# A change to a kernel

A Trainium2 kernel in Tile for eight cores. Each change is traced through the code before it is run; then its result is given, and at the end why.

## The inputs

From the reference program:

~~~python
D_MODEL = 1024
BATCH = 1
SEQ = 1024
DEPTH = 1
MIX_WIDTH = D_MODEL
POOL_CH = D_MODEL // 4
POOL_GROUPS = 4
POOL_GROUP_DIM = POOL_CH // POOL_GROUPS
POOL_WINDOWS = (2, 4, 8, 16)
CONV_CH = D_MODEL // 4
DW_CONV_LEN = 31
MEM_TOKENS = 256
MEM_HEADS = 4
MEM_CH = D_MODEL // 2
MEM_HEAD_DIM = MEM_CH // MEM_HEADS
IN_PROJ_WIDTH = POOL_CH + 2 * CONV_CH + MEM_CH
N_EXPERTS = 64
TOP_K = 8
EXPERT_DIM = D_MODEL // 4
SHARED_DIM = D_MODEL // 4
ROUTED_SCALE = 2.5
MOE_BLOCK = 128
LN_EPS = 1e-5
DEEPNORM_ALPHA = float((2 * DEPTH) ** 0.25)
DEEPNORM_BETA = float((8 * DEPTH) ** -0.25)
kernel_name = "hymba_pool_conformer_memattn_moe_deepnorm"
_drawn_inputs = setup_float32
def setup_float32(seed: int = 0) -> dict:
    key = jax.random.key(0)
    ks = jax.random.split(key, 26)
    f32 = jnp.float32
    nrm = lambda k, shape, scale: jax.random.normal(k, shape, f32) * scale
    L = DEPTH
    return {
        "x": nrm(ks[0], (BATCH, SEQ, D_MODEL), 1.0),
        "mem": nrm(ks[1], (BATCH, MEM_TOKENS, D_MODEL), 1.0),
        "w_in": nrm(ks[2], (L, D_MODEL, IN_PROJ_WIDTH), D_MODEL ** -0.5),
        "w_pool": nrm(ks[3], (L, POOL_GROUPS, POOL_GROUP_DIM, POOL_GROUP_DIM), POOL_GROUP_DIM ** -0.5),
        "pool_scale": 1.0 + nrm(ks[4], (L, POOL_CH), 0.02),
        "w_dw": nrm(ks[5], (L, DW_CONV_LEN, CONV_CH), DW_CONV_LEN ** -0.5),
        "b_dw": nrm(ks[6], (L, CONV_CH), 0.02),
        "conv_norm_g": 1.0 + nrm(ks[7], (L, CONV_CH), 0.02),
        "conv_norm_b": nrm(ks[8], (L, CONV_CH), 0.02),
        "w_kv": nrm(ks[9], (L, D_MODEL, 2 * MEM_CH), D_MODEL ** -0.5),
        "w_out": nrm(ks[10], (L, MIX_WIDTH, D_MODEL), MIX_WIDTH ** -0.5 * DEEPNORM_BETA),
        "ln1_g": 1.0 + nrm(ks[11], (L, D_MODEL), 0.02),
        "ln1_b": nrm(ks[12], (L, D_MODEL), 0.02),
        "w_router": nrm(ks[13], (L, D_MODEL, N_EXPERTS), D_MODEL ** -0.5),
        "router_bias": nrm(ks[14], (L, N_EXPERTS), 0.01),
        "w_gate": nrm(ks[15], (L, N_EXPERTS, D_MODEL, EXPERT_DIM), D_MODEL ** -0.5),
        "w_up": nrm(ks[16], (L, N_EXPERTS, D_MODEL, EXPERT_DIM), D_MODEL ** -0.5),
        "w_down": nrm(ks[17], (L, N_EXPERTS, EXPERT_DIM, D_MODEL), EXPERT_DIM ** -0.5 * DEEPNORM_BETA),
        "w_gate_sh": nrm(ks[18], (L, D_MODEL, SHARED_DIM), D_MODEL ** -0.5),
        "w_up_sh": nrm(ks[19], (L, D_MODEL, SHARED_DIM), D_MODEL ** -0.5),
        "w_down_sh": nrm(ks[20], (L, SHARED_DIM, D_MODEL), SHARED_DIM ** -0.5 * DEEPNORM_BETA),
        "ln2_g": 1.0 + nrm(ks[21], (L, D_MODEL), 0.02),
        "ln2_b": nrm(ks[22], (L, D_MODEL), 0.02),
        "mem_norm_g": 1.0 + nrm(ks[23], (D_MODEL,), 0.02),
        "mem_norm_b": nrm(ks[24], (D_MODEL,), 0.02),
    }
def setup_float32(seed=0):
    import zlib
    import numpy as np
    out = dict(_drawn_inputs(seed))
    spreads = {}
    factors = {'pool_scale': 10.256,
     'b_dw': 3.132,
     'conv_norm_g': 12.042,
     'conv_norm_b': 11.91,
     'ln2_g': 20.662,
     'ln2_b': 21.341,
     'mem_norm_g': 8.0,
     'mem_norm_b': 10.68}
    for name, (base, spread) in spreads.items():
        noise = np.random.default_rng([zlib.crc32(name.encode()), seed]).standard_normal(out[name].shape)
        drawn = base * np.exp(spread * noise) if base else spread * noise
        out[name] = __import__('jax').numpy.asarray(drawn.astype(out[name].dtype))
    for name, factor in factors.items():
        out[name] = (out[name] * factor).astype(out[name].dtype)
    return out
def setup_inputs():
    return {k: jnp.asarray(v).astype(jnp.bfloat16) for k, v in setup_float32(0).items()}
~~~

## The kernel

This version passes the check below. Parts that the changes do not touch are left out, as marked.

~~~python
import numpy as np
import ml_dtypes
import concourse.bass as bass
from concourse import mybir
F32 = mybir.dt.float32
F16 = mybir.dt.float16
BF = mybir.dt.bfloat16
U32 = mybir.dt.uint32
I32 = mybir.dt.int32
ALU = mybir.AluOpType
ACTF = mybir.ActivationFunctionType
AX = mybir.AxisListType
ALL8 = ("core_a", "core_b", "hbm")
# ... lines 14 to 31 stand in the diff
        t0 = 128 * c
        for g, w in enumerate((2, 4, 8, 16)):
            lo = w // 2
            hi = w - 1 - lo
            for t in range(128):
                a, b = max(t0 + t - lo, 0), min(t0 + t + hi + 1, 1024)
                for s in range(a, b):
# ... lines 39 to 42 left out
                    elif r < 0:
                        p16[c, r + 16, 512 + g * 128 + t] = v
                    else:
                        p16[c, r - 128 + 16, 512 + g * 128 + t] = v
        for j in range(8):
            p16[c, 8 * c + j, 1024 + j] = 1.0
        p32[c, 0:16, 0] = 0.0 if c == 0 else 1.0
# ... lines 50 to 55 stand in the diff
    return c16, p16, p32, cbf
def kernel(tc, ins, outs):
    nc = tc.nc
    x, mem = ins["x"], ins["mem"]
    out = outs[0]
    V, S, G, T, SP = nc.vector, nc.scalar, nc.gpsimd, nc.tensor, nc.sync
# ... lines 62 to 66 left out
    pid = SP.partition_id()
    from contextlib import ExitStack
    with ExitStack() as es:
        dram = es.enter_context(tc.tile_pool(name="dram", bufs=1, space=bass.MemoryType.DRAM))
        cp = es.enter_context(tc.sbuf_pool(name="cp", bufs=1))
        wp = es.enter_context(tc.sbuf_pool(name="wp", bufs=1))
        pt = es.enter_context(tc.psum_pool(name="pt", bufs=2))
        pm = es.enter_context(tc.psum_pool(name="pm", bufs=3))
        pa = es.enter_context(tc.psum_pool(name="pa", bufs=3))
        def PT(shape, dt=F16):
            return pt.tile(shape, dt, name="t", tag="t")
        def PM(shape, dt=F32):
            return pm.tile(shape, dt, name="m", tag="m")
# ... lines 80 to 102 stand in the diff
        V.memset(pw[:], -0.5)
# ... lines 104 to 115 stand in the diff
            cng = ap.tile([128, 256], BF, name="cng")
            cnb = ap.tile([128, 256], BF, name="cnb")
            wpl = ap.tile([128, 2, 128], BF, name="wpl")
            ln1g = ap.tile([128, 1024], BF, name="ln1g")
            ln1b = ap.tile([128, 1024], BF, name="ln1b")
            wr = ap.tile([128, 8, 64], BF, name="wr")
            rb = ap.tile([128, 64], BF, name="rb")
            V.memset(vecs[:], 0.0)
            V.memset(wpl[:], 0.0)
            SP.dma_start(out=cbf[:], in_=cbfd[:, :])
            SP.dma_start(out=mem_sb[:], in_=mem[0].rearrange("(t p) d -> p t d", p=128))
            SP.dma_start(out=vecs[0:8, :], in_=ins["mem_norm_g"][:].rearrange("(k p) -> k p", p=128))
            SP.dma_start(out=vecs[8:16, :], in_=ins["mem_norm_b"][:].rearrange("(k p) -> k p", p=128))
            SP.dma_start(out=vecs[16:18, :], in_=ins["pool_scale"][0].rearrange("(k p) -> k p", p=128))
            SP.dma_start(out=wkv[:], in_=ins["w_kv"][0].rearrange("(k p) c -> p k c", p=128))
            SP.dma_start(out=wdw[:], in_=ins["w_dw"][0])
            SP.dma_start(out=x_sb[:], in_=x[0, bass.ds(pid * 128, 128), :])
            SP.dma_start(out=xh[0:16, :], in_=x[0, bass.ds((pid * 128 + 1008) % 1024, 16), :])
            SP.dma_start(out=xh[16:32, :], in_=x[0, bass.ds((pid * 128 + 128) % 1024, 16), :])
            SP.dma_start(out=p32[:], in_=p32d[bass.ds(pid, 1), :, :].rearrange("o p f -> p (o f)"))
            SP.dma_start(out=c16[:], in_=c16d[:, :])
            win_v = ins["w_in"][0].rearrange("(k p) c -> p k c", p=128)
            SP.dma_start(out=win[:, :, 256:768], in_=win_v[:, :, 256:768])
            SP.dma_start(out=win[:, :, 0:256], in_=win_v[:, :, 0:256])
            SP.dma_start(out=win[:, :, 768:1280], in_=win_v[:, :, 768:1280])
            SP.dma_start(out=p16[:], in_=p16d[bass.ds(pid, 1), :, :].rearrange("o p f -> p (o f)"))
            SP.dma_start(out=bdw[:], in_=ins["b_dw"][0:1, :])
            for g in range(4):
                r0 = 64 * (g % 2)
                SP.dma_start(out=wpl[r0:r0 + 64, g // 2, r0:r0 + 64], in_=ins["w_pool"][0, g])
            SP.dma_start(out=cng[:], in_=ins["conv_norm_g"][0:1, :].to_broadcast([128, 256]))
            SP.dma_start(out=cnb[:], in_=ins["conv_norm_b"][0:1, :].to_broadcast([128, 256]))
            SP.dma_start(out=wout[:], in_=ins["w_out"][0].rearrange("(k p) c -> p k c", p=128))
            SP.dma_start(out=ln1g[:], in_=ins["ln1_g"][0:1, :].to_broadcast([128, 1024]))
            SP.dma_start(out=ln1b[:], in_=ins["ln1_b"][0:1, :].to_broadcast([128, 1024]))
            SP.dma_start(out=wr[:], in_=ins["w_router"][0].rearrange("(k p) c -> p k c", p=128))
            SP.dma_start(out=rb[:], in_=ins["router_bias"][0:1, :].to_broadcast([128, 64]))
# ... lines 153 to 160 stand in the diff
            def load_expert(ev, wgt, wdt):
# ... lines 162 to 177 stand in the diff
                    for t in range(2):
                        T.transpose(ps[:, k, 128 * t:128 * t + 128],
# ... lines 180 to 188 stand in the diff
            st = PM([128, 512])
            for k in range(8):
                T.matmul(st[:, 0:256], onesbf, memT[:, k, :], start=(k == 0), stop=(k == 7))
            for k in range(8):
                T.matmul(st[:, 256:512], onesbf, sq[:, k, :], start=(k == 0), stop=(k == 7))
            cb = PM([128, 2])
            for k in range(8):
                T.matmul(cb[:, 0:1], gwh[:, k, :], onesbf[:, 0:1], start=(k == 0), stop=False)
            for k in range(8):
                T.matmul(cb[:, 0:1], gwl[:, k, :], onesbf[:, 0:1], start=False, stop=(k == 7))
            for k in range(8):
                T.matmul(cb[:, 1:2], wkv[:, k, :], vT[:, 8 + k:9 + k], start=(k == 0), stop=(k == 7))
            kvp = PM([128, 256])
            for k in range(8):
# ... lines 203 to 230 stand in the diff
            ps = PT([128, 8, 128], BF)
            for k in range(8):
                T.transpose(ps[:, k, :], x_sb[:, k * 128:(k + 1) * 128], ibf)
            V.tensor_copy(xT[:, :, 16:144], ps[:])
            ps = PT([128, 8, 32], BF)
            for k in range(8):
                T.transpose(ps[:, k, :], xh[:, k * 128:(k + 1) * 128], ibf[0:32, 0:32])
            V.tensor_copy(xT[:, :, 0:16], ps[:, :, 0:16])
            V.tensor_copy(xT[:, :, 144:160], ps[:, :, 16:32])
            S.copy(xhT[:], ps[:])
            wps = PT([128, 2, 32], BF)
            for ct in range(2):
# ... lines 243 to 249 stand in the diff
            glu = ap.tile([128, 2, 160], F16, name="glu")
            for ct in range(2):
                va = PM([128, 160])
                vg = PM([128, 160])
                for k in range(8):
                    T.matmul(vg[:], win[:, k, 512 + ct * 128:640 + ct * 128], xT[:, k, :], start=(k == 0), stop=(k == 7))
                for k in range(8):
                    T.matmul(va[:], win[:, k, 256 + ct * 128:384 + ct * 128], xT[:, k, :], start=(k == 0), stop=(k == 7))
                th = ap.tile([128, 160], F32, name="th", tag="th", bufs=2)
                S.activation(th[:], vg[:], ACTF.Tanh, scale=0.5)
                V.scalar_tensor_tensor(glu[:, ct, :], th[:], 1.0, va[:], ALU.add, ALU.mult)
            cv = PA([128, 256])
            for ct in range(2):
                o = cv[:, ct * 128:(ct + 1) * 128]
                T.matmul(o, onesbf[0:1, :], bdw[:, ct * 128:(ct + 1) * 128], start=True, stop=False)
                for k in range(31):
                    T.matmul(o, glu[:, ct, k + 1:k + 129], diag[:, ct, k, :], start=False, stop=(k == 30))
            mxT = ap.tile([128, 8, 128], F16, name="mxT")
            def ln_stats(src_list, name):
                st6 = ap.tile([128, len(src_list), 6], F32, name="st6" + name)
                mv = ap.tile([128, 4], F32, name="mv" + name)
                for i, s_ in enumerate(src_list):
                    V.bn_stats(st6[:, i, :], s_)
                V.bn_aggr(mv[:, 0:2], st6[:].rearrange("p a b -> p (a b)"))
                V.tensor_scalar(mv[:, 2:3], mv[:, 1:2], EPS, None, ALU.add)
# ... lines 275 to 284 stand in the diff
            ps = PT([128, 2, 128])
            for ct in range(2):
                T.transpose(ps[:, ct, :], yc[:, ct * 128:(ct + 1) * 128], ident)
            V.tensor_scalar(mxT[:, 2:4, :], ps[:], 0.5, None, ALU.mult)
            uo = ap.tile([128, 256], F16, name="uo")
            uh = ap.tile([32, 256], F16, name="uh")
            up = PM([128, 256])
            for k in range(8):
                T.matmul(up[:], xT[:, k, 16:144], win[:, k, 0:256], start=(k == 0), stop=(k == 7))
            S.copy(uo[:], up[:])
            up2 = PM([32, 256])
            for k in range(8):
                T.matmul(up2[:], xhT[:, k, :], win[:, k, 0:256], start=(k == 0), stop=(k == 7))
            S.copy(uh[:], up2[:])
            dps = PM([128, 4, 128])
# ... lines 300 to 303 left out
            dT = ap.tile([128, 2, 128], F16, name="dT")
            for g in range(4):
                r0 = 64 * (g % 2)
                S.copy(dT[r0:r0 + 64, g // 2, :], dps[r0:r0 + 64, g, :])
            yp = PM([128, 2, 128])
            for c in range(2):
                T.matmul(yp[:, c, :], wpl[:, c, :], dT[:, c, :], start=True, stop=True)
            for c in range(2):
                V.tensor_scalar(mxT[:, c, :], yp[:, c, :], vT[:, 16 + c:17 + c], None, ALU.mult)
            qps = PM([128, 4, 128])
            for h in range(4):
                for k in range(8):
                    T.matmul(qps[:, h, :], win[:, k, 768 + h * 128:896 + h * 128], xT[:, k, 16:144], start=(k == 0), stop=(k == 7))
            qh = ap.tile([128, 4, 128], F16, name="qh")
# ... lines 318 to 324 stand in the diff
                    T.transpose(ps[:, 2 * h + t, :], kvg[:, 4 + h, 128 * t:128 * t + 128], ident)
            V.tensor_copy(vsb[:], ps[:].rearrange("p (h t) d -> p h t d", h=4))
            sc_ = 128.0 ** -0.5
# ... lines 328 to 336 stand in the diff
                    h = 2 * hp + hh
                    o = sp_[:, hh, :]
                    T.matmul(o, qh[:, h, :], kvg[:, h, 0:256], start=True, stop=False)
                    T.matmul(o, qh[:, h, :], kvg[:, h, 256:512], start=False, stop=False)
                    T.matmul(o, ql[:, h, :], kvg[:, h, 0:256], start=False, stop=True)
                V.tensor_reduce(nm[:, 2 * hp:2 * hp + 2], sp_[:], AX.X, ALU.max)
                V.tensor_scalar(nm[:, 2 * hp:2 * hp + 2], nm[:, 2 * hp:2 * hp + 2], -sc_, None, ALU.mult)
                for hh in range(2):
                    h = 2 * hp + hh
                    S.activation(pe[:, h, :], sp_[:, hh, :], ACTF.Exp, bias=nm[:, h:h + 1], scale=sc_, accum_out=den[:, h:h + 1])
                V.reciprocal(rden[:, 2 * hp:2 * hp + 2], den[:, 2 * hp:2 * hp + 2])
                for hh in range(2):
                    h = 2 * hp + hh
                    V.tensor_scalar(pn[:, h, :], pe[:, h, :], rden[:, h:h + 1], None, ALU.mult)
                ps = PT([128, 4, 128])
                for hh in range(2):
                    for t in range(2):
                        T.transpose(ps[:, 2 * hh + t, :], pn[:, 2 * hp + hh, 128 * t:128 * t + 128], ident)
                V.tensor_copy(pTs[:, 2 * hp:2 * hp + 2], ps[:].rearrange("p (h t) d -> p h t d", h=2))
            ops = PM([128, 4, 128])
            for h in range(4):
# ... lines 358 to 364 stand in the diff
                    T.matmul(mp[:], mxT[:, c, :], wout[:, c, n * 512:(n + 1) * 512], start=(c == 0), stop=(c == 7))
                V.scalar_tensor_tensor(r1[:, n * 512:(n + 1) * 512], x_sb[:, n * 512:(n + 1) * 512], ALPHA, mp[:], ALU.mult, ALU.add)
# ... lines 367 to 419 stand in the diff
            P1 = bp.tile([64, 1024], F16, name="P1")
# ... lines 421 to 519 stand in the diff
                inc = cc.remote_dma_broadcast_einops(rec[:], part[0:1024, :], remote_sem=cc.sems[0], rearrange="R (S p) f -> S p R f")
                cc.wait_inc(cc.sems[0], inc, acquire=[rec[:]])
            r2 = fp.tile([128, 1024], F32, name="r2")
            for n in range(2):
                f = PA([128, 512])
# ... lines 525 to 528 left out
                V.scalar_tensor_tensor(r2[:, n * 512:(n + 1) * 512], x1[:, n * 512:(n + 1) * 512], ALPHA, f[:], ALU.mult, ALU.add)
# ... lines 530 to 534 left out
            V.tensor_scalar(mv[:, 2:3], mv[:, 1:2], EPS, None, ALU.add)
            rstd_of(mv[:, 3:4], mv[:, 2:3], 1)
# ... lines 537 to 540 left out
            with tc.collective(replica_groups=GROUPS, shared_outs=[oall[:]], sems=1) as cc:
                inc = cc.remote_dma_broadcast_einops(oall[:], ob[:], remote_sem=cc.sems[0], repeat="R p f -> S p R f")
                cc.wait_inc(cc.sems[0], inc, acquire=[oall[:]])
            SP.dma_start(out=out[0].rearrange("(r p) f -> p r f", p=128), in_=oall[:])
~~~

## The check

Each version is built for the chip and then run in the instruction-level simulator with its race detector on. The run must end, and the outputs must be finite and agree with the reference within bounds. A version can fail by a data race, a semaphore race, a deadlock, NaN or inf, wrong values, a read of memory that it has not written, or a refusal by the build. The simulator fills memory that was never written with NaN and refuses most reads of bytes that still belong to an earlier tile. Tile gives a tile its slot at its first write; tiles of one tag take their slots in the order in which the code first writes them, while other ready work may be reordered; a deadlock over slots is found when the kernel is built. The race detector takes semaphore waits and drains, with what follows from them, as order. Queue order serves between TensorE's matmuls and transposes, except in the row-tile case below; on another engine it does not order a compute instruction's write after an earlier compute instruction's read, whatever the distance. It also counts as data races, when nothing orders them, two engines on one PSUM bank and 32-partition quadrant, reads included; two matmuls from different row tiles of one tiling mode into one bank and quadrant; and two Pool instructions in which different Q7 cores both read or both write the same 16 partitions, the cores being counted from each operand's start partition. A wait on an engine's compute instruction covers its earlier compute instructions. Most reads of SBUF or PSUM bytes last written under another tensor's name are refused, padding included.

## Change 1, to the kernel above

~~~diff
--- before.py
+++ after.py
@@ -14,18 +14,22 @@
 GROUPS = [list(range(8))]
 ALPHA = float(2 ** 0.25)
 EPS = 1e-5
-NPOS = 16
+CAP = 192
+HC = 96
+NX = 6
+NP = 8 + NX
 def input_shard_spec():
     return {"w_kv": (None, None, ALL8)}
 def _consts():
-    c16 = np.zeros((128, 512), np.float16)
+    c16 = np.zeros((128, 544), np.float16)
     c16[:, 0:128] = np.eye(128)
-    c16[:, 128:256] = np.arange(128)[None, :] + 1
-    c16[:, 256:384] = 128.0
-    c16[0:64, 384:448] = np.triu(np.ones((64, 64)), 1)
-    c16[0:64, 448] = np.arange(64)
-    c16[:, 456:464] = np.arange(8)[None, :] * 128 + np.arange(128)[:, None] + 1
-    c16[:, 464:465] = 1.0
+    c16[:, 128:320] = np.arange(CAP)[None, :] + 1
+    c16[:, 320:448] = CAP
+    c16[0:64, 448:512] = np.triu(np.ones((64, 64)), 1)
+    c16[0:64, 512] = np.arange(64)
+    c16[:, 513] = 1.0
+    c16[:, 520:528] = np.arange(8)[None, :] * 128 + np.arange(128)[:, None] + 1
+    c16[:, 528:533] = (np.arange(5)[None, :] + 1) * CAP
     p16 = np.zeros((8, 128, 1032), np.float16)
     p32 = np.zeros((8, 128, 16), np.float32)
     for c in range(8):
@@ -50,6 +54,7 @@
         p32[c, 16:32, 0] = 0.0 if c == 7 else 1.0
         p32[c, :, 1:9] = 8 * np.arange(8)[None, :] + c
         p32[c, :, 9] = 1024 + np.arange(128) + 1
+        p32[c, :, 10] = 1024 + HC + np.arange(128) + 1
     cbf = np.zeros((128, 256), ml_dtypes.bfloat16)
     cbf[:, 0:128] = np.eye(128)
     cbf[:, 128:256] = 1.0
@@ -80,23 +85,23 @@
         def PA(shape, dt=F32):
             return pa.tile(shape, dt, name="a", tag="a")
         xall = dram.tile([1024, 1024], F16, name="xall")
-        part = dram.tile([1152, 1024], BF, name="part")
-        c16 = cp.tile([128, 512], F16, name="c16")
+        part = dram.tile([1216, 1024], BF, name="part")
+        c16 = cp.tile([128, 544], F16, name="c16")
         cbf = cp.tile([128, 256], BF, name="cbf")
         p16 = cp.tile([128, 1032], F16, name="p16")
         p32 = cp.tile([128, 16], F32, name="p32")
         x1 = cp.tile([128, 1024], F16, name="x1")
         zero = cp.tile([128, 1024], BF, name="zero")
         pw = cp.tile([128, 256], F32, name="pw")
-        wg_e = wp.tile([128, 4, 8, 512], BF, name="wg_e")
-        wd_e = wp.tile([128, 4, 2, 1024], BF, name="wd_e")
+        wg_e = wp.tile([128, 6, 8, 512], BF, name="wg_e")
+        wd_e = wp.tile([128, 6, 2, 1024], BF, name="wd_e")
         wg_s = wp.tile([128, 8, 512], BF, name="wg_s")
         wd_s = wp.tile([128, 2, 1024], BF, name="wd_s")
         hTs = cp.tile([128, 2, 128], F16, name="hTs")
         ln2g = cp.tile([128, 1024], BF, name="ln2g")
         ln2b = cp.tile([128, 1024], BF, name="ln2b")
         ident = c16[:, 0:128]
-        iota1 = c16[:, 128:256]
+        iota1 = c16[:, 128:320]
         ibf = cbf[:, 0:128]
         onesbf = cbf[:, 128:256]
         V.memset(zero[:], 0.0)
@@ -104,12 +109,18 @@
         def rstd_of(dst, var_ap, n):
             G.tensor_tensor(dst, var_ap, pw[:, 0:n], ALU.pow)
         with tc.sbuf_pool(name="ap", bufs=1) as ap:
-            mem_sb = ap.tile([128, 2, 1024], BF, name="mem_sb")
-            wkv = ap.tile([128, 8, 128], BF, name="wkv")
+            win = ap.tile([128, 8, 1280], BF, name="win")
+            diag = ap.tile([128, 2, 31, 128], BF, name="diag")
             vecs = ap.tile([32, 128], BF, name="vecs")
+            vT = ap.tile([128, 32], BF, name="vT")
+            kvg = ap.tile([128, 8, 512], F16, name="kvg")
+            kvs = ap.tile([128, 512], F16, name="kvs")
+            mstk = ExitStack()
+            m1 = mstk.enter_context(tc.sbuf_pool(name="m1", bufs=1))
+            mem_sb = m1.tile([128, 2, 1024], BF, name="mem_sb")
+            wkv = m1.tile([128, 8, 128], BF, name="wkv")
             x_sb = ap.tile([128, 1024], BF, name="x_sb")
             xh = ap.tile([32, 1024], BF, name="xh")
-            win = ap.tile([128, 8, 1280], BF, name="win")
             wout = ap.tile([128, 8, 1024], BF, name="wout")
             wdw = ap.tile([31, 256], BF, name="wdw")
             bdw = ap.tile([1, 256], BF, name="bdw")
@@ -153,8 +164,6 @@
             SP.dma_start(out=wg_s[:, :, 0:256], in_=ins["w_gate_sh"][0].rearrange("(k p) c -> p k c", p=128))
             SP.dma_start(out=wg_s[:, :, 256:512], in_=ins["w_up_sh"][0].rearrange("(k p) c -> p k c", p=128))
             SP.dma_start(out=wd_s[:], in_=ins["w_down_sh"][0].rearrange("(k p) c -> p k c", p=128))
-            for i in range(9):
-                SP.dma_start(out=part[128 * i:128 * (i + 1), :], in_=zero[:])
             wgd = ins["w_gate"][0].rearrange("e (k p) c -> p e k c", p=128)
             wud = ins["w_up"][0].rearrange("e (k p) c -> p e k c", p=128)
             wdd = ins["w_down"][0].rearrange("e (k p) c -> p e k c", p=128)
@@ -162,16 +171,20 @@
                 SP.dma_start(out=wgt[:, :, 0:256], in_=wgd[:, bass.ds(ev, 1), :, :].rearrange("p o k c -> p (o k) c"))
                 SP.dma_start(out=wgt[:, :, 256:512], in_=wud[:, bass.ds(ev, 1), :, :].rearrange("p o k c -> p (o k) c"))
                 SP.dma_start(out=wdt, in_=wdd[:, bass.ds(ev, 1), :, :].rearrange("p o k c -> p (o k) c"))
-            for e in range(4):
+            for e in range(6):
                 load_expert(pid * 8 + e, wg_e[:, e], wd_e[:, e])
+                if e == 0:
+                    for i in range(4):
+                        SP.dma_start(out=part[256 * i:256 * (i + 1), :].rearrange("(a p) f -> p a f", p=128), in_=zero[:].unsqueeze(1).to_broadcast([128, 2, 1024]))
+                    SP.dma_start(out=part[1024:1152, :], in_=zero[:])
+                    SP.dma_start(out=part[1152:1216, :], in_=zero[0:64, :])
             SP.dma_start(out=ln2g[:], in_=ins["ln2_g"][0:1, :].to_broadcast([128, 1024]))
             SP.dma_start(out=ln2b[:], in_=ins["ln2_b"][0:1, :].to_broadcast([128, 1024]))
             vps = PT([128, 32], BF)
             T.transpose(vps[:], vecs[:], ibf[0:32, 0:32])
-            vT = ap.tile([128, 32], BF, name="vT")
             V.tensor_copy(vT[:], vps[:])
-            memT = ap.tile([128, 8, 256], BF, name="memT")
-            sq = ap.tile([128, 8, 256], F16, name="sq")
+            memT = m1.tile([128, 8, 256], BF, name="memT")
+            sq = m1.tile([128, 8, 256], F16, name="sq")
             for q in range(2):
                 ps = PT([128, 4, 256], BF)
                 for k in range(4):
@@ -180,9 +193,9 @@
                                     mem_sb[:, t, (4 * q + k) * 128:(4 * q + k + 1) * 128], ibf)
                 V.tensor_copy(memT[:, 4 * q:4 * q + 4, :], ps[:])
                 S.activation(sq[:, 4 * q:4 * q + 4, :], ps[:], ACTF.Square, scale=1.0 / 16.0)
-            prod = ap.tile([128, 8, 128], F32, name="prod")
-            gwh = ap.tile([128, 8, 128], F16, name="gwh")
-            gwl = ap.tile([128, 8, 128], F16, name="gwl")
+            prod = m1.tile([128, 8, 128], F32, name="prod")
+            gwh = m1.tile([128, 8, 128], F16, name="gwh")
+            gwl = m1.tile([128, 8, 128], F16, name="gwl")
             V.tensor_tensor(prod[:], wkv[:], vT[:, 0:8].unsqueeze(2).to_broadcast([128, 8, 128]), ALU.mult)
             V.tensor_copy(gwh[:], prod[:])
             V.tensor_tensor(gwl[:], prod[:], gwh[:], ALU.subtract)
@@ -203,28 +216,30 @@
                 T.matmul(kvp[:], gwh[:, k, :], memT[:, k, :], start=(k == 0), stop=False)
             for k in range(8):
                 T.matmul(kvp[:], gwl[:, k, :], memT[:, k, :], start=False, stop=(k == 7))
-            mu = ap.tile([128, 256], F32, name="mu")
-            msq = ap.tile([128, 256], F32, name="msq")
-            var = ap.tile([128, 256], F32, name="var")
-            rsm = ap.tile([128, 256], F32, name="rsm")
+            mu = m1.tile([128, 256], F32, name="mu")
+            msq = m1.tile([128, 256], F32, name="msq")
+            var = m1.tile([128, 256], F32, name="var")
+            rsm = m1.tile([128, 256], F32, name="rsm")
             cbs = ap.tile([128, 2], F32, name="cbs")
             V.tensor_scalar(mu[:], st[:, 0:256], 1.0 / 1024, None, ALU.mult)
             V.tensor_tensor(msq[:], mu[:], mu[:], ALU.mult)
             V.scalar_tensor_tensor(var[:], st[:, 256:512], 0.25, msq[:], ALU.mult, ALU.subtract)
             V.tensor_scalar(var[:], var[:], 0.0, EPS, ALU.max, ALU.add)
-            rstd_of(rsm[:], var[:], 256)
+            S.activation(var[:], var[:], ACTF.Sqrt)
+            V.reciprocal(rsm[:], var[:])
             V.tensor_scalar(cbs[:, 0:1], cb[:, 0:1], -1.0, None, ALU.mult)
             V.tensor_copy(cbs[:, 1:2], cb[:, 1:2])
-            t1 = ap.tile([128, 256], F32, name="t1")
-            kvs = ap.tile([128, 512], F16, name="kvs")
+            t1 = m1.tile([128, 256], F32, name="t1")
             V.scalar_tensor_tensor(t1[:], mu[:], cbs[:, 0:1], kvp[:], ALU.mult, ALU.add)
             V.tensor_tensor(t1[:], t1[:], rsm[:], ALU.mult)
             V.tensor_scalar(kvs[:, 0:256], t1[:], cbs[:, 1:2], None, ALU.add)
             V.scalar_tensor_tensor(kvs[:, 256:512], t1[:], cbs[:, 1:2], kvs[:, 0:256], ALU.add, ALU.subtract)
-            kvg = ap.tile([128, 8, 512], F16, name="kvg")
             with tc.collective(replica_groups=GROUPS, shared_outs=[kvg[:]], sems=1) as cc:
                 inc = cc.remote_dma_broadcast_einops(kvg[:], kvs[:], remote_sem=cc.sems[0], repeat="R p f -> S p R f")
                 cc.wait_inc(cc.sems[0], inc, acquire=[kvg[:]])
+            mstk.close()
+            astk = ExitStack()
+            a2 = astk.enter_context(tc.sbuf_pool(name="a2", bufs=1, reuse_waits="tile"))
             xT = ap.tile([128, 8, 160], BF, name="xT")
             xhT = ap.tile([128, 8, 32], BF, name="xhT")
             V.tensor_scalar(xh[:], xh[:], p32[0:32, 0:1], None, ALU.mult)
@@ -243,7 +258,6 @@
                 T.transpose(wps[:, ct, 0:31], wdw[:, ct * 128:(ct + 1) * 128], ibf[0:31, 0:31])
             wdT = ap.tile([128, 2, 32], F32, name="wdT")
             V.tensor_scalar(wdT[:, :, 0:31], wps[:, :, 0:31], 0.5, None, ALU.mult)
-            diag = ap.tile([128, 2, 31, 128], BF, name="diag")
             for ct in range(2):
                 for k in range(31):
                     V.tensor_scalar(diag[:, ct, k, :], ibf, wdT[:, ct, k:k + 1], None, ALU.mult)
@@ -275,10 +289,10 @@
                 rstd_of(mv[:, 3:4], mv[:, 2:3], 1)
                 return mv
             mv = ln_stats([cv[:]], "c")
-            yl = ap.tile([128, 256], F32, name="yl")
+            yl = a2.tile([128, 256], F32, name="yl")
             V.scalar_tensor_tensor(yl[:], cv[:], mv[:, 0:1], cng[:], ALU.subtract, ALU.mult)
             V.scalar_tensor_tensor(yl[:], yl[:], mv[:, 3:4], cnb[:], ALU.mult, ALU.add)
-            yth = ap.tile([128, 256], F32, name="yth")
+            yth = a2.tile([128, 256], F32, name="yth")
             S.activation(yth[:], yl[:], ACTF.Tanh, scale=0.5)
             yc = ap.tile([128, 256], F16, name="yc")
             V.scalar_tensor_tensor(yc[:], yth[:], 1.0, yl[:], ALU.add, ALU.mult)
@@ -318,7 +332,7 @@
             ql = ap.tile([128, 4, 128], F16, name="ql")
             S.copy(qh[:], qps[:])
             V.tensor_tensor(ql[:], qps[:], qh[:], ALU.subtract)
-            vsb = ap.tile([128, 4, 2, 128], F16, name="vsb")
+            vsb = a2.tile([128, 4, 2, 128], F16, name="vsb")
             ps = PT([128, 8, 128])
             for h in range(4):
                 for t in range(2):
@@ -328,9 +342,9 @@
             nm = ap.tile([128, 4], F32, name="nm")
             den = ap.tile([128, 4], F32, name="den")
             rden = ap.tile([128, 4], F32, name="rden")
-            pe = ap.tile([128, 4, 256], F32, name="pe")
-            pn = ap.tile([128, 4, 256], F16, name="pn")
-            pTs = ap.tile([128, 4, 2, 128], F16, name="pTs")
+            pe = a2.tile([128, 4, 256], F32, name="pe")
+            pn = a2.tile([128, 4, 256], F16, name="pn")
+            pTs = a2.tile([128, 4, 2, 128], F16, name="pTs")
             for hp in range(2):
                 sp_ = PM([128, 2, 256])
                 for hh in range(2):
@@ -358,7 +372,7 @@
                 for t in range(2):
                     T.matmul(ops[:, h, :], vsb[:, h, t, :], pTs[:, h, t, :], start=(t == 0), stop=(t == 1))
             S.copy(mxT[:, 4:8, :], ops[:])
-            r1 = ap.tile([128, 1024], F32, name="r1")
+            r1 = a2.tile([128, 1024], F32, name="r1")
             for n in range(2):
                 mp = PA([128, 512])
                 for c in range(8):
@@ -367,53 +381,56 @@
             mv = ln_stats([r1[:, 0:512], r1[:, 512:1024]], "1")
             V.scalar_tensor_tensor(r1[:], r1[:], mv[:, 0:1], ln1g[:], ALU.subtract, ALU.mult)
             V.scalar_tensor_tensor(x1[:], r1[:], mv[:, 3:4], ln1b[:], ALU.mult, ALU.add)
-            with tc.collective(replica_groups=GROUPS, shared_outs=[xall[:]], sems=1) as cc:
-                inc = cc.remote_dma_broadcast_einops(xall[:], x1[:], remote_sem=cc.sems[0], repeat="R p f -> S (R p) f")
-                cc.wait_inc(cc.sems[0], inc, acquire=[xall[:]])
-            x1T = ap.tile([128, 8, 128], F16, name="x1T")
-            ps = PT([128, 8, 128])
-            for k in range(8):
-                T.transpose(ps[:, k, :], x1[:, k * 128:(k + 1) * 128], ident)
-            S.copy(x1T[:], ps[:])
-            lg = PM([128, 64])
-            for k in range(8):
-                T.matmul(lg[:], x1T[:, k, :], wr[:, k, :], start=(k == 0), stop=(k == 7))
-            rt = ap.tile([128, 6, 64], F32, name="rt")
-            rs_ = ap.tile([128, 12], F32, name="rs_")
-            gt = ap.tile([128, 64], F16, name="gt")
-            S.activation(rt[:, 0, :], lg[:], ACTF.Tanh, scale=0.5)
-            V.tensor_scalar(rt[:, 1, :], rt[:, 0, :], 0.5, 0.5, ALU.mult, ALU.add)
-            V.tensor_tensor(rt[:, 2, :], rt[:, 1, :], rb[:], ALU.add)
-            V.max(rs_[:, 0:8], rt[:, 2, :])
-            V.match_replace(rt[:, 3, :], rs_[:, 0:8], rt[:, 2, :], -1e30)
-            V.tensor_tensor(rt[:, 4, :], rt[:, 2, :], rt[:, 3, :], ALU.not_equal)
-            V.scalar_tensor_tensor(rt[:, 5, :], rt[:, 1, :], 1.0, rt[:, 4, :], ALU.mult, ALU.mult, accum_out=rs_[:, 8:9])
-            V.reciprocal(rs_[:, 9:10], rs_[:, 8:9])
-            V.tensor_scalar(gt[:], rt[:, 5, :], rs_[:, 9:10], 2.5, ALU.mult, ALU.mult)
-            ps = PT([64, 128])
-            T.transpose(ps[:], gt[:], ident)
-            gTs = ap.tile([64, 128], F16, name="gTs")
-            V.tensor_copy(gTs[:], ps[:])
             gTa = cp.tile([64, 8, 128], F16, name="gTa")
-            with tc.collective(replica_groups=GROUPS, shared_outs=[gTa[:]], sems=1) as cc:
-                inc = cc.remote_dma_broadcast_einops(gTa[:], gTs[:], remote_sem=cc.sems[0], repeat="R e t -> S e R t")
-                cc.wait_inc(cc.sems[0], inc, acquire=[gTa[:]])
+            with tc.collective(replica_groups=GROUPS, shared_outs=[xall[:], gTa[:]], sems=2) as cc:
+                inc1 = cc.remote_dma_broadcast_einops(xall[:], x1[:], remote_sem=cc.sems[0], repeat="R p f -> S (R p) f")
+                x1T = a2.tile([128, 8, 128], F16, name="x1T")
+                ps = PT([128, 8, 128])
+                for k in range(8):
+                    T.transpose(ps[:, k, :], x1[:, k * 128:(k + 1) * 128], ident)
+                S.copy(x1T[:], ps[:])
+                lg = PM([128, 64])
+                for k in range(8):
+                    T.matmul(lg[:], x1T[:, k, :], wr[:, k, :], start=(k == 0), stop=(k == 7))
+                rt = a2.tile([128, 6, 64], F32, name="rt")
+                rs_ = a2.tile([128, 12], F32, name="rs_")
+                gt = a2.tile([128, 64], F16, name="gt")
+                S.activation(rt[:, 0, :], lg[:], ACTF.Tanh, scale=0.5)
+                V.tensor_scalar(rt[:, 1, :], rt[:, 0, :], 0.5, 0.5, ALU.mult, ALU.add)
+                V.tensor_tensor(rt[:, 2, :], rt[:, 1, :], rb[:], ALU.add)
+                V.max(rs_[:, 0:8], rt[:, 2, :])
+                V.match_replace(rt[:, 3, :], rs_[:, 0:8], rt[:, 2, :], -1e30)
+                V.tensor_tensor(rt[:, 4, :], rt[:, 2, :], rt[:, 3, :], ALU.not_equal)
+                V.scalar_tensor_tensor(rt[:, 5, :], rt[:, 1, :], 1.0, rt[:, 4, :], ALU.mult, ALU.mult, accum_out=rs_[:, 8:9])
+                V.reciprocal(rs_[:, 9:10], rs_[:, 8:9])
+                V.tensor_scalar(gt[:], rt[:, 5, :], rs_[:, 9:10], 2.5, ALU.mult, ALU.mult)
+                ps = PT([64, 128])
+                T.transpose(ps[:], gt[:], ident)
+                gTs = a2.tile([64, 128], F16, name="gTs")
+                V.tensor_copy(gTs[:], ps[:])
+                inc2 = cc.remote_dma_broadcast_einops(gTa[:], gTs[:], remote_sem=cc.sems[1], repeat="R e t -> S e R t")
+                cc.wait_inc(cc.sems[1], inc2, acquire=[gTa[:]])
+                cc.wait_inc(cc.sems[0], inc1, acquire=[xall[:]])
             gu = PM([128, 512])
             for k in range(8):
                 T.matmul(gu[:], x1T[:, k, :], wg_s[:, k, :], start=(k == 0), stop=(k == 7))
-            sg = ap.tile([128, 256], F32, name="sg")
-            hs = ap.tile([128, 256], F16, name="hs")
+            sg = a2.tile([128, 256], F32, name="sg")
+            hs = a2.tile([128, 256], F16, name="hs")
             S.activation(sg[:], gu[:, 0:256], ACTF.Silu)
             V.tensor_tensor(hs[:], sg[:], gu[:, 256:512], ALU.mult)
             ps = PT([128, 2, 128])
             for t in range(2):
                 T.transpose(ps[:, t, :], hs[:, t * 128:(t + 1) * 128], ident)
             V.tensor_copy(hTs[:], ps[:])
-        with tc.sbuf_pool(name="bp", bufs=1, reuse_waits="tile") as bp, tc.sbuf_pool(name="b2", bufs=2, reuse_waits="tile") as b2, tc.sbuf_pool(name="b3", bufs=3, reuse_waits="tile") as b3:
-            wg_f = bp.tile([128, 4, 8, 512], BF, name="wg_f")
-            wd_f = bp.tile([128, 4, 2, 1024], BF, name="wd_f")
-            for e in range(4):
-                load_expert(pid * 8 + 4 + e, wg_f[:, e], wd_f[:, e])
+            astk.close()
+        with ExitStack() as bs:
+            bp = bs.enter_context(tc.sbuf_pool(name="bp", bufs=1, reuse_waits="tile"))
+            b2 = bs.enter_context(tc.sbuf_pool(name="b2", bufs=2, reuse_waits="tile"))
+            b4 = bs.enter_context(tc.sbuf_pool(name="b4", bufs=4, reuse_waits="tile"))
+            wg_f = bp.tile([128, 2, 8, 512], BF, name="wg_f")
+            wd_f = bp.tile([128, 2, 2, 1024], BF, name="wd_f")
+            for e in range(2):
+                load_expert(pid * 8 + 6 + e, wg_f[:, e], wd_f[:, e])
             gflat = gTa[:].rearrange("e r t -> e (r t)")
             mask = bp.tile([64, 1024], F16, name="mask")
             incl = bp.tile([64, 1024], F16, name="incl")
@@ -421,99 +438,148 @@
             V.tensor_scalar(mask[:], gflat, 0.0, None, ALU.is_gt)
             V.tensor_tensor_scan(incl[:], mask[:], mask[:], 0.0, ALU.add, ALU.max)
             V.tensor_tensor(P1[:], incl[:], mask[:], ALU.mult)
-            cnt = bp.tile([64, 4], F32, name="cnt")
-            ci = bp.tile([64, 2], I32, name="ci")
-            xe = bp.tile([64, 1], F16, name="xe")
-            V.tensor_scalar(cnt[:, 0:1], incl[:, 1023:1024], -1.0, 0.0, ALU.add, ALU.max)
-            V.tensor_copy(ci[:, 0:1], cnt[:, 0:1])
-            V.tensor_single_scalar(ci[:, 1:2], ci[:, 0:1], 7, ALU.logical_shift_right)
-            V.tensor_copy(xe[:], ci[:, 1:2])
-            V.tensor_copy(cnt[:, 1:2], ci[:, 1:2])
-            stp = PM([64, 1])
-            T.matmul(stp[:], c16[0:64, 384:448], xe[:], start=True, stop=True)
-            V.tensor_copy(cnt[:, 2:3], stp[:])
-            dj = bp.tile([64, 8], F32, name="dj")
-            aj = bp.tile([64, 8], F32, name="aj")
-            sel = bp.tile([64, 16], F16, name="sel")
-            b1 = bp.tile([64, 8], F16, name="b1")
+            sel = bp.tile([64, NP], F16, name="sel")
             V.tensor_copy(sel[:, 0:8], p16[0:64, 1024:1032])
-            V.tensor_scalar(dj[:], p32[0:64, 1:9], cnt[:, 2:3], None, ALU.subtract)
-            V.tensor_scalar(aj[:], dj[:], 0.0, None, ALU.is_ge)
-            V.scalar_tensor_tensor(sel[:, 8:16], dj[:], cnt[:, 1:2], aj[:], ALU.is_lt, ALU.mult)
-            V.scalar_tensor_tensor(b1[:], dj[:], 1.0, sel[:, 8:16], ALU.add, ALU.mult)
-            bjp = PM([128, 16])
-            T.matmul(bjp[:, 0:8], c16[0:64, 256:384], b1[:], start=True, stop=True)
-            T.matmul(bjp[0:1, 8:16], c16[0:64, 448:449], sel[:, 8:16], start=True, stop=True)
-            ejs = bp.tile([1, 8], I32, name="ejs")
-            bjs = bp.tile([128, 8], F32, name="bjs")
-            V.tensor_copy(ejs[:], bjp[0:1, 8:16])
-            V.tensor_copy(bjs[:], bjp[:, 0:8])
-            psl = PM([128, 8, 32])
-            for tt in range(8):
-                T.matmul(psl[:, tt, 0:16], P1[:, tt * 128:(tt + 1) * 128], sel[:], start=True, stop=True)
-                T.matmul(psl[:, tt, 16:32], gTa[:, tt, :], sel[:], start=True, stop=True)
-            Psel = bp.tile([128, 8, 16], F32, name="Psel")
-            TG = bp.tile([128, 8, 16, 2], F16, name="TG")
-            V.tensor_copy(Psel[:, :, 0:8], psl[:, :, 0:8])
-            V.tensor_tensor(Psel[:, :, 8:16], psl[:, :, 8:16], bjs[:].unsqueeze(1).to_broadcast([128, 8, 8]), ALU.subtract)
-            V.tensor_copy(TG[:, :, :, 0], c16[:, 456:464].unsqueeze(2).to_broadcast([128, 8, 16]))
-            V.tensor_copy(TG[:, :, :, 1], psl[:, :, 16:32])
-            def expert_block(i):
-                if i < 4:
-                    wg, wd = wg_e[:, i], wd_e[:, i]
-                elif i < 8:
-                    wg, wd = wg_f[:, i - 4], wd_f[:, i - 4]
-                else:
-                    wgt = b2.tile([128, 8, 512], BF, name="wgx")
-                    wdt = b2.tile([128, 2, 1024], BF, name="wdx")
-                    load_expert(SP.value_load(ejs[0:1, i - 8:i - 7], min_val=0, max_val=63), wgt, wdt[:])
-                    wg, wd = wgt[:], wdt[:]
-                R = b2.tile([128, 8, 128], F16, name="R")
+            Psel = bp.tile([128, 8, NP], F32, name="Psel")
+            TG = bp.tile([128, 8, NP, 2], F16, name="TG")
+            V.tensor_copy(TG[:, :, :, 0], c16[:, 520:528].unsqueeze(2).to_broadcast([128, 8, NP]))
+            def tables(lo, hi):
+                n = hi - lo
+                psl = PM([128, 8, 2, n])
+                for tt in range(8):
+                    T.matmul(psl[:, tt, 0, :], P1[:, tt * 128:(tt + 1) * 128], sel[:, lo:hi], start=True, stop=True)
+                    T.matmul(psl[:, tt, 1, :], gTa[:, tt, :], sel[:, lo:hi], start=True, stop=True)
+                return psl
+            psl = tables(0, 8)
+            V.tensor_copy(Psel[:, :, 0:8], psl[:, :, 0, :])
+            V.tensor_copy(TG[:, :, 0:8, 1], psl[:, :, 1, :])
+            def index(i):
+                R = b2.tile([128, 8, CAP], F16, name="R")
                 for tt in range(8):
                     V.tensor_scalar(R[:, tt, :], iota1, Psel[:, tt, i:i + 1], None, ALU.is_equal)
-                tb = PM([128, 2])
-                for tt in range(8):
-                    T.matmul(tb[:], R[:, tt, :], TG[:, tt, i, :], start=(tt == 0), stop=(tt == 7))
-                gi = b3.tile([128, 1], U32, name="gi")
-                si = b3.tile([128, 1], U32, name="si")
-                zf = b3.tile([128, 2], F32, name="zf")
-                V.tensor_scalar(gi[:], tb[:, 0:1], -1.0, 0.0, ALU.add, ALU.max)
-                V.tensor_scalar(zf[:, 0:1], tb[:, 0:1], 0.0, p32[:, 9:10], ALU.is_equal, ALU.mult)
-                V.scalar_tensor_tensor(si[:], tb[:, 0:1], -1.0, zf[:, 0:1], ALU.add, ALU.add)
-                V.tensor_copy(zf[:, 1:2], tb[:, 1:2])
-                xg = b3.tile([128, 1024], F16, name="xg")
-                G.indirect_dma_start(out=xg[:], out_offset=None, in_=xall[:, :],
-                                     in_offset=bass.IndirectOffsetOnAxis(ap=gi[:, 0:1], axis=0))
-                ps = PT([128, 8, 128])
-                for k in range(8):
-                    T.transpose(ps[:, k, :], xg[:, k * 128:(k + 1) * 128], ident)
-                xgT = b2.tile([128, 8, 128], F16, name="xgT")
-                S.copy(xgT[:], ps[:])
-                gu = PM([128, 512])
-                for k in range(8):
-                    T.matmul(gu[:], xgT[:, k, :], wg[:, k, :], start=(k == 0), stop=(k == 7))
-                sg = b2.tile([128, 256], F32, name="sg")
-                h = b2.tile([128, 256], F16, name="h")
-                S.activation(sg[:], gu[:, 0:256], ACTF.Silu)
-                V.scalar_tensor_tensor(h[:], sg[:], zf[:, 1:2], gu[:, 256:512], ALU.mult, ALU.mult)
-                ps2 = PT([128, 2, 128])
-                for t in range(2):
-                    T.transpose(ps2[:, t, :], h[:, t * 128:(t + 1) * 128], ident)
-                hT = b2.tile([128, 2, 128], F16, name="hT")
-                V.tensor_copy(hT[:], ps2[:])
-                y = b3.tile([128, 1024], BF, name="y")
-                for n in range(2):
-                    yp = PA([128, 512])
-                    for t in range(2):
-                        T.matmul(yp[:], hT[:, t, :], wd[:, t, n * 512:(n + 1) * 512], start=(t == 0), stop=(t == 1))
-                    if n == 0:
-                        V.tensor_copy(y[:, 0:512], yp[:])
-                    else:
-                        S.copy(y[:, 512:1024], yp[:])
-                G.indirect_dma_start(out=part[:, :], out_offset=bass.IndirectOffsetOnAxis(ap=si[:, 0:1], axis=0),
-                                     in_=y[:], in_offset=None, compute_op=ALU.add)
-            for i in range(NPOS):
-                expert_block(i)
+                tb = PM([HC, 2, 2])
+                for c in range(2):
+                    for tt in range(8):
+                        T.matmul(tb[:, c, :], R[:, tt, c * HC:(c + 1) * HC], TG[:, tt, i, :], start=(tt == 0), stop=(tt == 7))
+                gi = b4.tile([HC, 2], U32, name="gi")
+                si = b4.tile([HC, 2], U32, name="si")
+                zf = b4.tile([HC, 4], F32, name="zf")
+                V.tensor_scalar(gi[:], tb[:, :, 0], -1.0, 0.0, ALU.add, ALU.max)
+                V.scalar_tensor_tensor(zf[:, 0:2], tb[:, :, 0], 0.0, p32[0:HC, 9:11], ALU.is_equal, ALU.mult)
+                V.scalar_tensor_tensor(si[:], tb[:, :, 0], -1.0, zf[:, 0:2], ALU.add, ALU.add)
+                V.tensor_copy(zf[:, 2:4], tb[:, :, 1])
+                xg = []
+                for c in range(2):
+                    xc = b4.tile([HC, 1024], F16, name="xg%d" % c)
+                    G.indirect_dma_start(out=xc[:], out_offset=None, in_=xall[:, :],
+                                         in_offset=bass.IndirectOffsetOnAxis(ap=gi[:, c:c + 1], axis=0))
+                    xg.append(xc)
+                return xg, si, zf
+            def weights(i):
+                if i < 6:
+                    return wg_e[:, i], wd_e[:, i]
+                if i < 8:
+                    return wg_f[:, i - 6], wd_f[:, i - 6]
+                wgt = b2.tile([128, 8, 512], BF, name="wgx")
+                wdt = b2.tile([128, 2, 1024], BF, name="wdx")
+                load_expert(SP.value_load(ejs[0:1, i - 8:i - 7], min_val=0, max_val=63), wgt, wdt[:])
+                return wgt[:], wdt[:]
+            def xpose(xg):
+                xgT = b2.tile([128, 8, 2, HC], F16, name="xgT")
+                for q in range(2):
+                    ps = PT([128, 4, 2, HC])
+                    for k in range(4):
+                        for c in range(2):
+                            T.transpose(ps[:, k, c, :], xg[c][:, (4 * q + k) * 128:(4 * q + k + 1) * 128], ident[0:HC, 0:HC])
+                    S.copy(xgT[:, 4 * q:4 * q + 4], ps[:])
+                return xgT
+            def hidden(xgT, wg):
+                xf = xgT[:].rearrange("p k c n -> p k (c n)")
+                gp = PM([128, 2, CAP])
+                up = PM([128, 2, CAP])
+                for j in range(2):
+                    for k in range(8):
+                        T.matmul(gp[:, j, :], wg[:, k, j * 128:(j + 1) * 128], xf[:, k, :], start=(k == 0), stop=(k == 7))
+                sg = b2.tile([128, 2, CAP], F32, name="sg")
+                S.activation(sg[:], gp[:], ACTF.Silu)
+                for j in range(2):
+                    for k in range(8):
+                        T.matmul(up[:, j, :], wg[:, k, 256 + j * 128:384 + j * 128], xf[:, k, :], start=(k == 0), stop=(k == 7))
+                hT = b2.tile([128, 2, CAP], BF, name="hT")
+                V.tensor_tensor(hT[:], sg[:], up[:], ALU.mult)
+                return hT
+            prev = []
+            def down(hT, wd, zf, si):
+                cur = []
+                for c in range(2):
+                    y = b4.tile([HC, 1024], BF, name="y%d" % c)
+                    for n in range(2):
+                        yp = PA([HC, 512])
+                        for t in range(2):
+                            T.matmul(yp[:], hT[:, t, c * HC:(c + 1) * HC], wd[:, t, n * 512:(n + 1) * 512], start=(t == 0), stop=(t == 1))
+                        if n == 0:
+                            V.tensor_scalar(y[:, 0:512], yp[:], zf[:, 2 + c:3 + c], None, ALU.mult)
+                        else:
+                            S.activation(y[:, 512:1024], yp[:], ACTF.Copy, scale=zf[:, 2 + c:3 + c])
+                    G.indirect_dma_start(out=part[:, :], out_offset=bass.IndirectOffsetOnAxis(ap=si[:, c:c + 1], axis=0),
+                                         in_=y[:], in_offset=None, compute_op=ALU.add)
+            def extras():
+                cnt = bp.tile([64, 4], F32, name="cnt")
+                kk = bp.tile([64, 8], F32, name="kk")
+                xe = bp.tile([64, 1], F16, name="xe")
+                V.tensor_copy(cnt[:, 0:1], incl[:, 1023:1024])
+                V.tensor_scalar(kk[:, 0:5], c16[0:64, 528:533], cnt[:, 0:1], 0.0, ALU.is_lt, ALU.add, accum_out=cnt[:, 1:2])
+                V.tensor_copy(xe[:], cnt[:, 1:2])
+                stp = PM([64, 1])
+                T.matmul(stp[:], c16[0:64, 448:512], xe[:], start=True, stop=True)
+                V.tensor_copy(cnt[:, 2:3], stp[:])
+                dj = bp.tile([64, NX], F32, name="dj")
+                aj = bp.tile([64, NX], F32, name="aj")
+                b1 = bp.tile([64, NX], F16, name="b1")
+                V.tensor_scalar(dj[:], p32[0:64, 1:1 + NX], cnt[:, 2:3], None, ALU.subtract)
+                V.tensor_scalar(aj[:], dj[:], 0.0, None, ALU.is_ge)
+                V.scalar_tensor_tensor(sel[:, 8:NP], dj[:], cnt[:, 1:2], aj[:], ALU.is_lt, ALU.mult)
+                V.scalar_tensor_tensor(b1[:], dj[:], 1.0, sel[:, 8:NP], ALU.add, ALU.mult)
+                bjp = PM([128, 16])
+                T.matmul(bjp[:, 0:NX], c16[0:64, 320:448], b1[:], start=True, stop=True)
+                T.matmul(bjp[0:1, 8:8 + NX], c16[0:64, 512:513], sel[:, 8:NP], start=True, stop=True)
+                T.matmul(bjp[0:1, 14:15], c16[0:64, 513:514], xe[:], start=True, stop=True)
+                ejs = bp.tile([1, 8], I32, name="ejs")
+                bjs = bp.tile([128, NX], F32, name="bjs")
+                V.tensor_copy(ejs[:, 0:7], bjp[0:1, 8:15])
+                V.tensor_copy(bjs[:], bjp[:, 0:NX])
+                psl = tables(8, NP)
+                V.tensor_tensor(Psel[:, :, 8:NP], psl[:, :, 0, :], bjs[:].unsqueeze(1).to_broadcast([128, 8, NX]), ALU.subtract)
+                V.tensor_copy(TG[:, :, 8:NP, 1], psl[:, :, 1, :])
+                return ejs
+            ET = mybir.EngineType
+            with tc.manual_schedule(engines={ET.PE, ET.Pool, ET.DVE, ET.Activation}):
+                NF = 9
+                tabs = [index(0), index(1)]
+                ejs = extras()
+                tabs.append(index(2))
+                xT_ = xpose(tabs[0][0])
+                wdp = hp = None
+                for i in range(NF):
+                    wg, wd = weights(i)
+                    nx = xpose(tabs[i + 1][0]) if i + 1 < NF else None
+                    h = hidden(xT_, wg)
+                    if i + 3 < NF:
+                        tabs.append(index(i + 3))
+                    if i:
+                        down(hp, wdp, tabs[i - 1][2], tabs[i - 1][1])
+                    xT_, hp, wdp = nx, h, wd
+                down(hp, wdp, tabs[NF - 1][2], tabs[NF - 1][1])
+            nxr = nc.values_load(ejs[0:1, 6:7], min_val=0, max_val=48)
+            def more(j):
+                if j >= NX:
+                    return
+                with tc.If(nxr > 8 * j):
+                    xg, si, zf = index(8 + j)
+                    wg, wd = weights(8 + j)
+                    down(hidden(xpose(xg), wg), wd, zf, si)
+                    more(j + 1)
+            more(1)
         with tc.sbuf_pool(name="fp", bufs=1) as fp:
             rec = fp.tile([128, 8, 1024], BF, name="rec")
             with tc.collective(replica_groups=GROUPS, shared_outs=[rec[:]], sems=1) as cc:
~~~

### Trace

1. The diff, in order.
   - Constants: `CAP = 192`, `HC = 96`, `NX = 6`, `NP = 14`; the c16 columns are re-laid out to 544; p32 gains column 10.
   - `part` grows to 1216 rows; `wg_e`/`wd_e` hold 6 experts; `iota1` is 192 wide.
   - Phase A: pools `m1` and `a2`, moved tiles, zero fill of `part` after expert 0, Sqrt plus reciprocal for `rsm`.
   - The two collectives become one with two semaphores.
   - Phase B: pools bp, b2 (2), b4 (4); `tables`, `index`, `xpose`, `hidden`, `down`, `extras`, a software pipeline under `tc.manual_schedule`, nested `tc.If`.

2. Constants. Is any column read at a wrong place? 128:320 holds 1..192, 320:448 holds 192, 448:512 the triangle, 512 arange(64), 513 ones, 520:528 token numbers, 528:533 holds 192..960. Readers: `iota1` 128:320, `c16[0:64, 320:448]` for bjs, 448:512 for the prefix, 512:513 and 513:514, 520:528, 528:533. Each agrees. All values are integers up to 1024, exact in fp16.

3. Row bounds of `part`. An empty slot has tb = 0, so si = -1 + 1025 + p = 1024 + p for c=0, and -1 + 1121 + p for c=1; at p = 95 that is 1215, inside 1216. The zero fill writes 4 × 256 rows, then 1024:1152 and 1152:1216: all 1216 rows. `zero` is written by a memset above it.

4. Extra blocks. For a count of 200, `is_lt` over 192, 384, ... gives 1; for 192 it gives 0; for 1024 it gives 5. The total over experts is at most 8192 // 192 = 42, under 48 = 8·6. `bjp[0:1, 8:15]` is written by 8:14 and 14:15, so `ejs[:, 0:7]` reads written words. `nxr` is column 6, the total. Closed.

5. PSUM widths. `gp`, `up`: 2·192·4 = 1536 bytes. xpose `ps`: 4·2·96·2 = 1536. `tables(0, 8)`: 8·2·8·4 = 512. `yp`: 2048. All fit one bank, and 2 + 3 + 3 slots fill eight banks. `tb` runs group c=0 to its end before c=1; the Trainium skill's PSUM page says a first matmul clears bits, not data, so columns 0:2 keep their sums.

6. Phase A pools. Could `m1` tiles be read after `mstk.close()`? `kvs`, `kvg`, `vT`, `diag`, `win` were moved to `ap`; memT, sq, gwh, gwl, wkv, t1, rsm have their last readers above the close. `a2` tiles are last read before `astk.close()`: x1T in the `gu` matmuls, hs in the transposes. Closed. `S.activation(var[:], var[:], ACTF.Sqrt)` then reciprocal gives 1/sqrt(var + EPS), with var clamped at 0 first.

7. SBUF in phase A. cp about 15504 bytes, wp 49152 + 24576 + 8192 + 4096 = 86016. Early `ap` tiles are about 74 KB and m1 27648, near 203 KB together. After m1 closes, later `ap` tiles (about 11.6 KB) and a2 (about 22 KB) bring near 209 KB. The SBUF page gives about 208 KiB = 212992 bytes. Whether later `ap` tiles can use m1's range is the pool's business; nothing printed forces a refusal.

8. SBUF in phase B. bp about 32 KB, b2 2·(3072 + 8192 + 4096 + 3072 + 1536 + 768) = 41472, b4 2·4·2048·2 = 32768 plus small tiles. With 101.5 KB of cp and wp, about 207 KB: it fits, narrowly.

9. Collective. `sems=2`: inc1 belongs to `cc.sems[0]`, inc2 to `cc.sems[1]`, each with its own wait and acquire. No increment can stand in for the other. xall is first gathered after both waits.

10. Pipeline slots. Which tags live across iterations? `xgT` and `hT` in b2: at trip i, xpose(i+1) is made while xgT(i) waits for hidden(i): two. hT(i) is made while hT(i-1) waits for down(i-1): two. Both meet bufs=2.
    `xg0`/`xg1` in b4: index(0), (1), (2), then at trip 0 xpose(1) is written before index(3); four tiles, with the oldest already consumed. Fine.

11. `si` and `zf`, also in b4 with bufs=4. Their last readers are in `down`: `zf[:, 2 + c:3 + c]` as a scale, and `si[:, c:c + 1]` as the scatter offset. The written order is:
    - before the loop: index(0), index(1), extras, index(2): slots 0, 1, 2;
    - trip 0: xpose(1), hidden(0), index(3): slot 3; `if i:` is false, so no down;
    - trip 1: xpose(2), hidden(1), `tabs.append(index(4))`, then `down(hp, wdp, tabs[0][2], tabs[0][1])`.
    At index(4) the tiles of 0, 1, 2, 3 are all still unread by down, so no slot is free. Five live sets would be needed: i-1, i, i+1, i+2, i+3.

12. Does anything free slot 0 before index(4) writes? Slot 0 of `zf` frees only after down(0)'s `V.tensor_scalar(y[:, 0:512], ...)` and `S.activation(y[:, 512:1024], ...)`. index(4) writes zf with `V.scalar_tensor_tensor(zf[:, 0:2], ...)` on the same DVE. The block is `tc.manual_schedule(engines={ET.PE, ET.Pool, ET.DVE, ET.Activation})`, by its name the written order on those engines. DVE then holds the zf(4) write ahead of down(0)'s DVE read, and that write waits for the read behind it. The same cycle binds `si`: its V write in index(4) waits for the Pool scatter of down(0), which needs y from DVE, queued behind the write.
    Only a free reordering of DVE could move down(0) ahead, and the manual block names DVE. A middle trip, i = 4, has the same shape: index(7) wants the slot of tab 3 before down(3).

13. Other places. `wgx` is taken once in the loop (i = 8) and again at each level of `more`, over two slots. Scatters add into `part` at unique rows within each DMA, and successive ones share one DRAM tile that Tile tracks. `hidden` takes 2 PM slots plus one for `tb`: three, matching bufs=3.

14. Forecast. Arithmetic, indices and banks close. The remaining fault is the slot cycle over `zf` and `si`: four buffers for five live sets, with the freeing reader written after the blocked writer on an engine kept in written order. It needs no timing and would be found at build as a deadlock. The residual doubt is whether the manual block really pins that order, and the narrow space total.

Verdict before the run: it deadlocks (chance of passing: 14 in 100).

### Result

The version was refused by the build.

~~~text
ValueError: Not enough space for pool "m1" with 27 kb per partition, max_allocated=0 in MemoryType.SB. There was 24.84375 kb per partition left
Pool allocated at kernel.py:136
~~~

## Trying a fix

The message says pool m1 asks for 27 KB per partition with 24.84375 KB left. The new m1 sums to 27648 bytes: mem_sb, memT, sq and prod 4096 each; wkv, gwh and gwl 2048 each; mu, msq, var, rsm and t1 1024 each. Beside it stand cp 15520, wp 86016 after the growth to six experts, and ap near 85856, whose later tiles are reserved from the start, contrary to step 7. A repair must save 2208 bytes without enlarging ap. The last readers of mem_sb, the transposes, are written before prod's first write, and both take 4096 bytes: one shared tag brings m1 to 23552. Separately, steps 11 and 12 hold for si and zf; each needs five slots, so bufs=5 is given.

~~~diff
--- before.py
+++ after.py
@@ -118,5 +118,5 @@
             mstk = ExitStack()
             m1 = mstk.enter_context(tc.sbuf_pool(name="m1", bufs=1))
-            mem_sb = m1.tile([128, 2, 1024], BF, name="mem_sb")
+            mem_sb = m1.tile([128, 2, 1024], BF, name="mem_sb", tag="mp")
             wkv = m1.tile([128, 8, 128], BF, name="wkv")
             x_sb = ap.tile([128, 1024], BF, name="x_sb")
@@ -194,5 +194,5 @@
                 V.tensor_copy(memT[:, 4 * q:4 * q + 4, :], ps[:])
                 S.activation(sq[:, 4 * q:4 * q + 4, :], ps[:], ACTF.Square, scale=1.0 / 16.0)
-            prod = m1.tile([128, 8, 128], F32, name="prod")
+            prod = m1.tile([128, 8, 128], F32, name="prod", tag="mp")
             gwh = m1.tile([128, 8, 128], F16, name="gwh")
             gwl = m1.tile([128, 8, 128], F16, name="gwl")
@@ -463,6 +463,6 @@
                         T.matmul(tb[:, c, :], R[:, tt, c * HC:(c + 1) * HC], TG[:, tt, i, :], start=(tt == 0), stop=(tt == 7))
                 gi = b4.tile([HC, 2], U32, name="gi")
-                si = b4.tile([HC, 2], U32, name="si")
-                zf = b4.tile([HC, 4], F32, name="zf")
+                si = b4.tile([HC, 2], U32, name="si", tag="si", bufs=5)
+                zf = b4.tile([HC, 4], F32, name="zf", tag="zf", bufs=5)
                 V.tensor_scalar(gi[:], tb[:, :, 0], -1.0, 0.0, ALU.add, ALU.max)
                 V.scalar_tensor_tensor(zf[:, 0:2], tb[:, :, 0], 0.0, p32[0:HC, 9:11], ALU.is_equal, ALU.mult)
~~~

m1 then needs 23 KB of 24.84 KB, and a2, about 21952 bytes, fits the same room. The write of prod waits only for transposes written before it, so no slot cycle arises. Phase B sums to about 208 KB of bytes in thousands, still below the limit after 64 more bytes. Five slots remove the wait of index(4) on down(0). The pipeline, the conditional blocks and the merged collective have not yet been reached by any run, so a hidden fault there is the main risk. Chance of passing: 60 in 100.

The patched version passed the check.

The run confirms that the patched version builds and passes; it was not run on a chip. The shared tag cures the space fault: prod follows mem_sb in one slot, leaving 1888 bytes for m1. It gives up only overlap between prod's writes and mem_sb's transposes. The extra si and zf slots follow from the written order, but no run tested them alone, so their need is not proven.

## Why change 1 failed

An SBUF pool needs its full size where it is opened, beside the full size of every SBUF pool still open around it. The refusal gives this rule: its remainder fits the byte sums only if the tiles that `ap` first writes after `mstk.close()` count too. `a2` opens later and is not part of it. Before the change `wp` held four experts, 24576 bytes less per partition.

The slot rule bears on `si` and `zf`, though this refusal does not report it: on an engine kept in written order, a tile needs a free slot at its first write, so no read that frees the slot may be written behind it or wait for work written behind it.

On a chip. The build refuses this version, so no program exists and nothing reaches a chip.

The trace in hindsight. Step 7 went wrong. It had "near 203 KB together" for `cp`, `wp`, early `ap` and `m1`, and assumed that the "about 11.6 KB" of later `ap` tiles might lie in `m1`'s range: "nothing printed forces a refusal". `m1` is opened inside `with tc.sbuf_pool(name="ap", bufs=1) as ap:`, so `ap` stays open around it. The sum is about 101520 + 85856 + 27648 = 215024 bytes against about 212,800. A total that close to the limit was left in rounded KB, and step 14 kept it only as a residual doubt.

Steps 11, 12 and 14 put the slot cycle over `zf` and `si` first. The count of five live sets against four buffers agrees with the printed loop, but the first build stopped at the space error, and the patched version already has five buffers for each. No run shows that cycle as a refusal.

Step 6 has a slip without effect: `kvs`, `kvg`, `vT`, `diag` and `win` were not moved to `ap`. The removed lines already read `ap.tile`; only their place in the code moved up, ahead of `m1`.

To carry over. When tiles are moved into an SBUF pool that opens and closes inside a longer-lived one, add in bytes the inner pool and every SBUF pool still open around it, including tiles that those first write after the inner pool has closed, and compare that sum with the limit where the inner pool opens.
